# A change to a kernel

A Trainium2 kernel in raw Bass. Each change is traced through the code before it is run; then its result is given, and at the end why.

## The inputs

From the reference program:

~~~python
D_MODEL = 1024
BATCH = 1
SEQ = 512
DEPTH = 1
HEAD_DIM = 64
ATT_SLOTS = 8
DIL_PATTERNS = ((128, 1), (512, 4), (2048, 16))
N_DIL = 3
ATT_SUBHEADS = ATT_SLOTS * N_DIL
ATT_BLOCK = 128
ATT_Q = ATT_SUBHEADS * HEAD_DIM
ATT_KV = ATT_SLOTS * HEAD_DIM
ALIBI_MAX_EXP = 8.0
CONV_CH = 512
CONV_K = 31
MLSTM_HEADS = 4
MLSTM_DH = 128
MLSTM_W = MLSTM_HEADS * MLSTM_DH
MLSTM_CONV_K = 4
MLSTM_CHUNK = 128
N_BRANCH = 3
N_GROUPS_MOE = 4
EXPERTS_PER_GROUP = 8
N_EXPERTS = N_GROUPS_MOE * EXPERTS_PER_GROUP
TOP_K = 2
D_EXPERT = 256
MOE_BLOCK = 128
PLE_DIM = 256
EPS = 1e-6
SPLITS = (ATT_Q, ATT_KV, ATT_KV, 2 * CONV_CH, MLSTM_W, MLSTM_W, MLSTM_W, MLSTM_W,
          MLSTM_HEADS, MLSTM_HEADS, N_BRANCH * D_MODEL)
D_IN = sum(SPLITS)
SPLIT_IDX = tuple(int(c) for c in np.cumsum(SPLITS)[:-1])
kernel_name = "hybrid_dilated_conv_mlstm_hmoe"
~~~

The reference program's inputs, by name, type and shape:

~~~text
x: float32 [1, 512, 1024]
p: float32 [1, 1, 512, 256]
g_mix: float32 [1, 1024]
w_in: float32 [1, 1024, 8712]
conv_w: float32 [1, 31, 512]
conv_b: float32 [1, 512]
conv_ln_g: float32 [1, 512]
conv_ln_b: float32 [1, 512]
mlstm_conv_w: float32 [1, 4, 1024]
mlstm_conv_b: float32 [1, 1024]
mlstm_i_bias: float32 [1, 4]
mlstm_f_bias: float32 [1, 4]
w_br_att: float32 [1, 512, 1024]
w_br_conv: float32 [1, 512, 1024]
w_br_mlstm: float32 [1, 512, 1024]
w_out: float32 [1, 1024, 1024]
g_ffn: float32 [1, 1024]
w_router_g: float32 [1, 1024, 4]
b_router_g: float32 [1, 4]
w_router_e: float32 [1, 1024, 32]
b_router_e: float32 [1, 32]
w_exp_gate: float32 [1, 32, 1024, 256]
w_exp_up: float32 [1, 32, 1024, 256]
w_exp_down: float32 [1, 32, 256, 1024]
g_ple: float32 [1, 1024]
w_ple_gate: float32 [1, 1024, 1024]
w_ple_proj: float32 [1, 256, 1024]
g_final: float32 [1024]
~~~

## The kernel

This version passes the check below. Parts that the changes do not touch are left out, as marked.

~~~python
from contextlib import ExitStack
import numpy as np
import concourse.bass as bass
from concourse import mybir
F32 = mybir.dt.float32
F32R = mybir.dt.float32r
I32 = mybir.dt.int32
ALU = mybir.AluOpType
ACT = mybir.ActivationFunctionType
AXX = mybir.AxisListType.X
P = 128
D = 1024
SEQ = 512
T = SEQ // P
KD = D // P
# ... lines 16 to 45 left out
for _name, _n in (("ident", P), ("upper", P), ("ones", P), ("mean", P), ("causal", P),
# ... lines 47 to 51 left out
NCONST = _at
G_MIX, G_FFN, G_PLE, CONV_W, CONV_B, LN_G, LN_B, MCONV, EPS_COL, IF_BIAS, NCHAN = (
    0, 8, 16, 24, 148, 152, 156, 160, 200, 201, 202)
def constants():
# ... lines 56 to 60 left out
    put("ident", row == col)
# ... lines 62 to 86 left out
def build(nc, x, consts, chan, g_mix, r_bias, g_final, w_cm, w_tm, w_if, w_gate, w_branch, w_out,
          w_router, w_expert, w_pg, w_pp, pT, out):
    expert_rows = nc.dram_tensor("expert_rows", [2 * SEQ, D], F32, kind="Internal").ap()
    x2_rows = nc.dram_tensor("x2_rows", [SEQ, D], F32, kind="Internal").ap()
    bound_rows = nc.dram_tensor("bound_rows", [4 * SEQ], F32, kind="Internal").ap()
    with ExitStack() as ctx:
# ... lines 93 to 96 left out
        def sem(name):
            return ctx.enter_context(nc.semaphore(name))
        x_sb = sb("x_sb", [P, T, D])
        hT = sb("hT", [P, KD, SEQ])
        mT = sb("mT", [P, KD, SEQ])
        cst = sb("cst", [P, NCONST])
# ... lines 103 to 107 left out
        x_parts = parts_in("x_parts", "x_sb", [P, T * D])
# ... lines 109 to 117 left out
        def const(name, rows=P):
            at, n = _C[name]
            return cst[0:rows, at:at + n]
        ident, ones = const("ident"), const("ones")
# ... lines 122 to 165 left out
        xn = Place(4).take(T, D)
        gmix_row = Place(33).take(D)
# ... lines 168 to 180 left out
        ple_rows = [Place(at, memory).take(D) for at, memory in ((16, yflat), (20, yflat), (16, arena), (20, arena))]
        x_flat = x_sb[:, :, :].rearrange("p t d -> p (t d)")
        hT_flat = hT[:, :, :].rearrange("p k s -> p (k s)")
        up_w = [Place(16).take(4096), yflat[:, 0:4096]] + [Place(at).take(4096) for at in (48, 88, 0, 64)] + [hT_flat]
        down_w = [Place(32).take(2048), yflat[:, 4096:6144]] + [Place(at).take(2048) for at in (40, 112, 104)]\
            + [x_flat[:, 0:2 * D], x_flat[:, 2 * D:4 * D]]
# ... lines 187 to 195 left out
        work = cst[:, 5 * P:5 * P + 1792]
        xT = [work[:, b * 512:(b + 1) * 512].rearrange("p (k h s) -> p k h s", k=KD // 2, h=2) for b in range(2)]
        h_high, h_low = mT_parts, hT_parts
        wtm_high = x_parts[:, 0:3 * D].rearrange("p (k c) -> p k c", k=KD)
        w_if_high = x_parts[:, 0:KD * 36].rearrange("p (k c) -> p k c", k=KD)
        w_if_low_parts = Place(16, low_parts).take(KD, 36)
        cm_high = [cm_high_b, x_parts[:, 3 * D:4 * D]]
        gate_high = [x_parts[:, br * D:(br + 1) * D] for br in range(3)]
# ... lines 204 to 208 left out
        wb_high = [x_parts[:, 3 * D:3 * D + 512], x_parts[:, 3 * D + 512:4 * D], Place(30, y_parts).take(4 * P)]
# ... lines 210 to 212 left out
        pple_w = hT_flat[:, 0:2 * D].rearrange("p (k d) -> p k d", k=2)
        p_in = hT_flat[:, 2 * D:2 * D + 2 * SEQ].rearrange("p (k s) -> p k s", k=2)
        junk1, junk3 = bias_flat[:, 0:D], Place(72).take(D)
        junk2 = nc.alloc_sbuf_tensor_at("junk2", [P, 512], mybir.dt.bfloat16, offset=offset_of["cst"] + 4 * (5 * P + 1536))[:, :]
# ... lines 217 to 221 left out
        sg6 = Place(76).take(2, D)
        pl = Place(96)
        yk01, yk23 = pl.take(2, 2, D), Place(56).take(2, 2, D)
        yk = [yk01[:, 0], yk01[:, 1], yk23[:, 0], yk23[:, 1]]
        gfin_sb = Place(84).take(D)
# ... lines 227 to 230 left out
        x2_halves = x2_rows.rearrange("s (h c) -> (s h) c", h=2)
        expert_halves = expert_rows.rearrange("s (h c) -> (s h) c", h=2)
        GU, HT, Y, HIT, HIT_WEIGHT, OVER_HIT = (MM, S_1), S_4, (OUT, S_16), PA, S_16, PB
# ... lines 234 to 271 left out
        nmx = small[:, 38:40]
        den = small[:, 40:48]
        rden = small[:, 48:56]
        ucol = sb("ucol", [P, T, 4])
        ecol = sb("ecol", [P, T, 4])
        square_halves, mean_halves = small[:, 58:62], small[:, 62:66]
        last_mean = (small[:, 56:57], small[:, 57:58], ss4[:, T - 1:T])
        LAST_COLUMNS = (slice(0, 512), slice(512, 768), slice(768, D))
        slope_now = sb("slope_now", [P, 6])
        md = sb("md", [P, 2, T])
        x_loaded = [sem(f"x_loaded{t}") for t in range(T)]
        chan_loaded = sem("chan_loaded")
        ident_loaded = sem("ident_loaded")
        consts_loaded = sem("consts_loaded")
        w_if_then_down_loaded = sem("w_if_then_down_loaded")
        params_loaded = sem("params_loaded")
        cell_set = sem("cell_set")
        x_squared = sem("x_squared")
        rooted = sem("rooted")
        ln_root = sem("ln_root")
        dve_step = sem("dve_step")
        act_step = sem("act_step")
        x_normed = sem("x_normed")
        x_turned = sem("x_turned")
        gmix_then_rows_loaded = sem("gmix_then_rows_loaded")
        w_if_rounded = sem("w_if_rounded")
        w_if_split = sem("w_if_split")
        if_projected = sem("if_projected")
        gates_step = sem("gates_step")
        picked = sem("picked")
        routing_mm = sem("routing_mm")
        x2_spilled = sem("x2_spilled")
        prefix_ready = sem("prefix_ready")
        columns_read = sem("columns_read")
        bound_moved = sem("bound_moved")
        matrix_then_down_loaded = [sem(f"matrix_then_down_loaded{s}") for s in range(4)]
        cm_done = sem("cm_done")
        rounded = sem("rounded")
        h_rounded = sem("h_rounded")
        h_split = sem("h_split")
        cm_split = sem("cm_split")
        tm_split = sem("tm_split")
        gate_split = sem("gate_split")
        branch_rounded = sem("branch_rounded")
        branch_split = sem("branch_split")
        y_rounded = sem("y_rounded")
        y_split = sem("y_split")
        tm_loaded = sem("tm_loaded")
        tm_done = sem("tm_done")
# ... lines 321 to 395 left out
        rows_loaded = [sem(f"rows_loaded{t}") for t in range(T)]
# ... lines 397 to 403 left out
        pg_sig = sem("pg_sig")
        x4_ready = sem("x4_ready")
        x4_squared = sem("x4_squared")
        out_ready = sem("out_ready")
        stored = sem("stored")
        N_PARAMS = 2
        TM_AFTER = 6
        CONV_IN_UNIT = (15, 18, 21, 23, 25, 27, 29, 30, 31)
        CONV_LAST_ROUND = (15, 20, 25, 29, 31, 31, 31, 31, 31)
        OVER_KNOWN = 10
        SCATTERED = NEXP // ROWS * 16
        CM_ORDER = 8
        WO_ROUNDED = ROUNDS * (CM_ORDER + 1) + 3 * KD
        MERGED_ROUNDED, WO_REST_ROUNDED, PG_ROUNDED = (WO_ROUNDED + q * KD for q in (1, 2, 3))
        WO_SPLIT, MERGED_SPLIT, WO_REST_SPLIT, PG_SPLIT = (3 * KD + q * KD for q in range(4))
        MEMORY, ATTENTION = 0, 1
        takes_wait = sb("takes_wait", [1, 4])
        block = ctx.enter_context(nc.Block())
        @block.sync
        def _(sp):
            sp.dma_start(chn[:, :], chan).then_inc(chan_loaded, 16)
            for t in range(T):
                sp.dma_start(x_sb[:, t, :], x[t * P:(t + 1) * P, :]).then_inc(x_loaded[t], 16)
                if t == 0:
                    sp.dma_start(gmix_row, g_mix.partition_broadcast(P)).then_inc(gmix_then_rows_loaded, 16)
                    sp.dma_start(cst[:, 0:P], consts[:, 0:P]).then_inc(ident_loaded, 16)
            def column_weights(r, n):
                sp.wait_ge(cm_done, r * CM_ORDER + n + 1)
                sp.dma_start(wcm[:, n % 4, :], w_cm[r, n, :, :]).then_inc(matrix_then_down_loaded[n % 4], 16)
            column_weights(0, 0)
            sp.dma_start(w_if_low, w_if.rearrange("p (k c) -> p k c", k=KD)).then_inc(w_if_then_down_loaded, 16)
            for n in range(1, 4):
                column_weights(0, n)
            sp.dma_start(cst[:, P:], consts[:, P:]).then_inc(consts_loaded, 16)
            for dst, src in ((r_b[:, :], r_bias.partition_broadcast(P)), (wr_sb[:, :, :], w_router)):
                sp.dma_start(dst, src).then_inc(params_loaded, 16)
            def token_weights(r):
                sp.wait_ge(if_projected, 1)
                sp.dma_start(wtm, w_tm[r, :, :, :]).then_inc(tm_loaded, 16)
            column_weights(0, 4)
            token_weights(0)
            column_weights(0, 5)
            sp.wait_ge(prefix_ready, 6)
            sp.dma_start(bound_rows.rearrange("(h s) -> h s", h=4), rows[0:4, 2, :]).then_inc(bound_moved, 16)
            column_weights(0, 6)
            sp.wait_ge(bound_moved, 16)
            sp.dma_start(mb.rearrange("p h s -> p (h s)"), bound_rows.partition_broadcast(P)).then_inc(bound_moved, 16)
            column_weights(0, 7)
            for r in range(1, ROUNDS):
# ... lines 453 to 471 left out
            def up_weights_in_halves(n):
                for half in range(2):
                    part = slice(half * 2048, (half + 1) * 2048)
# ... lines 475 to 483 left out
            for t in range(T):
                if t == T - 1:
                    sp.wait_ge(branch_done, 3 * KD - 1)
                sp.dma_start(x_sb[:, t, :], x[t * P:(t + 1) * P, :]).then_inc(x_loaded[t], 16)
            down_weights(RING)
            up_weights(6)
            sp.wait_ge(merged, FREE + KD)
            for n in range(2):
                up_weights(n)
                down_weights(n)
            down_weights(2)
            down_weights(RING + 1)
            sp.wait_ge(x2_mm, T)
            up_weights(2)
            up_weights(3)
            def store_x2(t):
                sp.wait_ge(x2_ready, T + t + 1 + (t == T - 1))
                sp.dma_start(x2_rows[t * P:(t + 1) * P, :], x_sb[:, t, :]).then_inc(x2_spilled, 16)
            for t in range(T - 1):
                store_x2(t)
                if t == 1:
                    sp.wait_ge(x2_spilled, 2 * 16)
                    sp.wait_ge(x2_squared, T + 2)
# ... lines 507 to 513 stand in the diff
            up_weights_in_halves(5)
            sp.wait_ge(x2_spilled, T * 16)
            sp.wait_ge(x2_squared, 2 * T)
            sp.wait_ge(x2_turned, 2 * T + 1)
            down_weights(6)
            for n in range(RING, NEXP):
                if DOWN_RING <= n < IN_ORDER:
                    sp.wait_ge(down_done, n + 1 - DOWN_RING)
                    down_weights(n)
                sp.wait_ge(up_done, n + 1 - RING)
                up_weights(n)
                if n > IN_ORDER:
                    sp.wait_ge(down_done, n - DOWN_RING)
                    down_weights(n - 1)
            sp.wait_ge(down_done, NEXP - DOWN_RING)
            down_weights(NEXP - 1)
            def x2_row_back(t):
                sp.dma_start(x_sb[:, t, :], x2_rows[t * P:(t + 1) * P, :]).then_inc(rows_loaded[t], 16)
            sp.wait_ge(up_done, 28)
            sp.dma_start(pple_w, w_pp).then_inc(pw_loaded, 16)
            sp.dma_start(p_in, pT).then_inc(pw_loaded, 16)
            sp.dma_start(pg_w[0], w_pg[0, :, :]).then_inc(pg_loaded[0], 16)
            sp.wait_ge(down_done, 29)
            sp.dma_start(pg_w[1], w_pg[1, :, :]).then_inc(pg_loaded[1], 16)
            for t in range(2):
                x2_row_back(t)
            sp.wait_ge(routed, 1)
            n_over = sp.value_load(ctl[0:1, 0:1], min_val=0, max_val=MAX_OVER)
            for b in range(ROWS):
                sp.wait_ge(rows_scattered[b], SCATTERED)
            with sp.If(n_over > 0):
                with sp.Fori(0, MAX_OVER) as j:
                    with sp.If(j < n_over):
                        sp.wait_ge(down_done, NEXP + j)
                        e = sp.value_load(ctl[0:1, bass.ds(j + 1, 1)], min_val=0, max_val=NEXP - 1)
                        sp.dma_start(up_w[3], w_expert[e, :, 0:4096]).then_inc(ov_w, 16)
                        sp.dma_start(down_w[3], w_expert[e, :, 4096:6144]).then_inc(ov_w, 16)
                sp.wait_ge(ov_all, 1)
            for t in range(T):
                if t >= 2:
                    x2_row_back(t)
                if t == 0:
                    for cols, loaded in ((slice(0, 512), rows_loaded[0]), (slice(512, D), gmix_then_rows_loaded)):
                        for k in range(2):
                            sp.dma_start(yk[0][:, k, cols], expert_rows[k * SEQ:k * SEQ + P, cols]).then_inc(loaded, 16)
                    continue
                for k in range(2):
                    sp.dma_start(yk[t][:, k, :],
                                 expert_rows[k * SEQ + t * P:k * SEQ + (t + 1) * P, :]).then_inc(rows_loaded[t], 16)
                if t == 1:
                    sp.dma_start(gfin_sb, g_final.partition_broadcast(P)).then_inc(params_loaded, 16)
            for t in range(T - 1):
                sp.wait_ge(out_ready, t + 1)
                sp.dma_start(out[t * P:(t + 1) * P, :], x_sb[:, t, :]).then_inc(stored, 16)
            sp.wait_ge(x4_ready, T)
            sp.dma_start(out[(T - 1) * P:T * P, 0:512], x_sb[:, T - 1, 0:512]).then_inc(stored, 16)
            sp.wait_ge(out_ready, T)
            sp.dma_start(out[(T - 1) * P:T * P, 512:D], x_sb[:, T - 1, 512:D]).then_inc(stored, 16)
            sp.wait_ge(stored, (T + 1) * 16)
        @block.scalar
        def _(act):
            roots = [0]
            def root(dst, total, squared, count):
                roots[0] += 1
                act.wait_ge(squared, count)
                act.activation(dst, total, ACT.Sqrt, scale=1.0 / D, bias=chn[:, EPS_COL:EPS_COL + 1]).then_inc(rooted, 1)
# ... lines 580 to 582 left out
            for t in range(T):
# ... lines 584 to 586 left out
                act.activation(junk1, x_sb[:, t, :], ACT.Square, accum_out=ss[:, t:t + 1]).then_inc(x_squared, 1)
# ... lines 588 to 802 left out
                            round_gate((dt + 1) % 2, b)
                    if br == 0 and dt:
                        round_branch(dt, 2)
                    if br and dt and dt < KD - 1:
                        round_branch(dt + 1, br - 1)
                if dt == 0:
                    for br in range(2):
                        round_branch(1, br)
            for dt in range(KD):
                merged_rounding(dt)
            act.wait_ge(branch_done, 3 * KD)
            wo_rounding(1, 0, KD)
            for i in range(2 * T):
                t, total = i % T, (square_halves, ss2)[i // T]
                act.wait_ge(x2_ready, i + 1 + (i == 2 * T - 1))
                if i:
                    act.wait_ge(x2_squared, i)
                act.activation(junk2, x_sb[:, t, i // T * 512:(i // T + 1) * 512], ACT.Square,
                               accum_out=total[:, t:t + 1]).then_inc(x2_squared, 1)
                if i >= T:
                    act.wait_ge(x2_squared, i + 1)
# ... lines 824 to 829 stand in the diff
            act.activation(per[:, 0, 0, :], per[:, 0, 1, :], ACT.Exp).then_inc(act_step, 1)
            def gate_sigmoid(n, b2):
                act.wait_ge(up_done, n + 1)
                act.activation(sgx[b2], GU[b2][:, 0:P], ACT.Sigmoid, scale=table_w(1, n)).then_inc(gate_sig, 1)
            def hidden_copy(n, b2):
                act.wait_ge(h_turned, n + 1)
                act.activation(hx[b2], HT[:, 0:P].rearrange("p (j s) -> p j s", j=2), ACT.Copy).then_inc(hx_ready, 1)
            def scale_rows(n, b2, slot, scattered):
                act.wait_ge(down_done, n + 1)
                if scattered is not None:
                    act.wait_ge(rows_scattered[slot], scattered)
                act.activation(yr[slot], Y[b2][:, :], ACT.Copy, scale=table_w(0, n)).then_inc(y_scaled, 1)
            act.wait_ge(table_ready, 2)
            def round_pg(k):
                b, part = k // 4, slice(k % 4 * D, (k % 4 + 1) * D)
                if k % 4 == 0:
                    act.wait_ge(pg_loaded[b], 16)
                act.activation(pg_high[b][:, part], pg_w[b][:, part], ACT.Copy,
                               scale=chn[:, G_PLE + k:G_PLE + k + 1]).then_inc(rounded, 1)
            for n in range(NEXP + 1):
                if n:
# ... lines 851 to 881 left out
            for t in range(T):
# ... lines 883 to 887 left out
                act.activation(junk3, x_sb[:, t, :], ACT.Square, accum_out=ss3[:, t:t + 1]).then_inc(x3_squared, 1)
            root(rr3, ss3, x3_squared, T)
            act.wait_ge(tail_rstd, 1)
            for t in range(T - 1):
# ... lines 892 to 903 left out
                act.activation(sg6[:, t % 2], x_sb[:, t, :], ACT.Square, accum_out=ss4[:, t:t + 1]).then_inc(x4_squared, 1)
                root(rr4[:, t:t + 1], ss4[:, t:t + 1], x4_squared, t + 1)
            for piece, cols in enumerate(LAST_COLUMNS):
# ... lines 907 to 909 left out
                act.activation(sg6[:, 1, cols], (S_1, S_4, PA)[piece][:, 0:cols.stop - cols.start],
# ... lines 911 to 916 left out
            act.activation(x_sb[:, T - 1, 0:512], ple_rows[T - 1][:, 0:512], ACT.Copy, scale=rr4[:, T - 1:T]).then_inc(x4_ready, 1)
        @block.tensor
        def _(pe):
            def mm(out, lhsT, rhs, start=True, stop=True):
                return pe.matmul(out, lhsT, rhs, start=start, stop=stop)
            def split_product(out, high, low, rhs_high, rhs_low, first, last_one):
                mm(out, high, rhs_high, first, False)
                mm(out, high, rhs_low, False, False)
                return mm(out, low, rhs_high, False, last_one)
# ... lines 926 to 929 left out
            for t in range(T):
                pe.wait_ge(x_normed, t + 1)
                for half in range(2):
                    for k in range(4):
                        last = pe.transpose(turn_banks[t][half][:, k * P:(k + 1) * P],
                                            xn[:, t, (4 * half + k) * P:(4 * half + k + 1) * P], ident)
                    last.then_inc(x_turned, 1)
            def first_column_tile():
                pe.wait_ge(rounded, 1)
                pe.wait_ge(h_split, 1)
                for k in range(KD):
                    pe.wait_ge(h_rounded, 2 * T - 1 + k // 4)
                    mm(PA[:, :], cm_high[0][:, k * P:(k + 1) * P], h_high[:, k, :], k == 0, False)
                pe.wait_ge(cm_split, 1)
                for k in range(KD):
                    mm(PA[:, :], wcm_low[:, 0, k * P:(k + 1) * P], h_high[:, k, :], False, False)
                for k in range(KD):
                    pe.wait_ge(h_split, 2 * T - 1 + k // 4)
                    last = mm(PA[:, :], cm_high[0][:, k * P:(k + 1) * P], h_low[:, k, :], False, k == KD - 1)
# ... lines 949 to 955 left out
            def turn_columns():
                pe.wait_ge(act_step, 5)
                for q, row in enumerate((1, 4)):
                    for t in range(T):
                        last = pe.transpose(TR[:, (q * T + t) * 4:(q * T + t) * 4 + 4],
                                            rows[0:4, row, t * P:(t + 1) * P], ident[0:4, 0:4])
                last.then_inc(gates_step, 1)
            def column_tile(r, n):
                pe.wait_ge(cm_split, r * CM_ORDER + n + 1)
                pe.wait_ge(bank_read[n % 2], FREE + 6 * r + n // 2)
                for k in range(KD):
                    part = slice(k * P, (k + 1) * P)
# ... lines 968 to 970 left out
            def token_tile(r, u):
# ... lines 972 to 974 left out
                for k in range(KD):
                    part = slice(u * P, (u + 1) * P)
# ... lines 977 to 979 left out
            def scores(r, u):
# ... lines 981 to 984 left out
                for g, bank, keys, k0 in ((1, S_4, kT, 0), (2, S_16, k_swapped, 0), (0, S_1, kT, near)):
                    lo = (1 - s if g == 2 else s) * HEAD
                    n = (i + 1) * P - k0
                    last = mm(bank[:, 0:n], qT[lo:lo + HEAD, g, i * P:(i + 1) * P], keys[lo:lo + HEAD, k0:k0 + n])
                last.then_inc(scores_done, 1)
            def turn(r, u):
# ... lines 991 to 994 left out
                for j in range(u % 4 + 1):
                    last = pe.transpose(TR[:, j * P:(j + 1) * P], psm[:, u % 2, j * P:(j + 1) * P], ident)
                last.then_inc(probs_turned, 1)
            def pv(r, u):
# ... lines 999 to 1002 left out
                for j in range(i + 1):
                    last = mm(OUT[:, i * HEAD:(i + 1) * HEAD], pT_sb[:, u % 2, j * P:(j + 1) * P],
                              tmv[:, j, s * HEAD:(s + 1) * HEAD], j == 0, j == i)
                last.then_inc(pv_done, 1)
            def memory_scores(r, j):
# ... lines 1008 to 1012 left out
                mm(MM[:, 0:(T - j) * P], qk[:, 1, j * P:(j + 1) * P], qk[:, 0, j * P:]).then_inc(m_scores, 1)
            def conv_mean(bank, terms):
                for c in range(ROUNDS):
                    last = mm(bank[:, :], const("mean"), terms[:, c, :], c == 0, c == ROUNDS - 1)
                last.then_inc(ln_mm, 1)
            def merge_gate(dt, br, first=0, end=KD):
# ... lines 1019 to 1022 left out
                for k in range(first, end):
                    part = slice(k * P, (k + 1) * P)
# ... lines 1025 to 1028 left out
            def merge_branch(dt, br):
# ... lines 1030 to 1035 left out
                for k in range(4):
                    part = slice(k * P, (k + 1) * P)
# ... lines 1038 to 1074 left out
            def memory_out(r):
                pe.wait_ge(negmax_ready, r * 8 + 8)
                pe.wait_ge(m_weighted, (r + 1) * T)
                for i in range(T):
                    bank, at = (S_1, S_4)[i // 2], (i % 2) * (DH + 1)
                    for j in range(i + 1):
                        q0 = M_AT[j] + (i - j) * P
                        last = mm(bank[:, at:at + DH + 1], wms[:, q0:q0 + P], tmv[:, j, 2 * P:3 * P + 1], j == 0, j == i)
# ... lines 1083 to 1085 left out
            def memory_turn(r):
                pv(r, 7)
                pe.wait_ge(ym_ready, r + 1)
                for i in range(T):
                    last = pe.transpose(MM[:, i * P:(i + 1) * P], ym[:, i, :], ident)
                last.then_inc(ym_turned, 1)
            def attention_turn(r):
                pe.wait_ge(att_out, FREE + 2 * r + 2)
                for i in range(T):
                    last = pe.transpose(TR[:, i * P:(i + 1) * P], oatt[:, i, :], ident)
# ... lines 1096 to 1132 left out
            def project(i, first=0, end=3 * KD):
                half, tokens = i // T, slice(i % T * P, (i % T + 1) * P)
# ... lines 1135 to 1139 left out
                for n, (part, k) in list(enumerate(last_tile_last if i == 0 else by_part))[first:end]:
# ... lines 1141 to 1148 left out
                    last = mm(bank[:, :], (merged_high, merged_high, merged_low)[part][:, k, tokens],
# ... lines 1150 to 1153 left out
            def turn_rows(t, rows_ready, value, done, read):
                for half in range(2):
# ... lines 1156 to 1158 left out
                    for k in range(4):
                        last = pe.transpose((S_16, OUT)[half][:, k * P:(k + 1) * P],
                                            x_sb[:, t, (4 * half + k) * P:(4 * half + k + 1) * P], ident)
                    last.then_inc(done, 1)
            def turn_half(i):
                t, half = i % T, i // T
                for k in range(4):
# ... lines 1166 to 1170 left out
                    last = pe.transpose((S_16, OUT)[(i + (k // 2 if i == 2 * T - 1 else 0)) % 2][:, at * P:(at + 1) * P],
                                        x_sb[:, t, (4 * half + k) * P:(4 * half + k + 1) * P], ident)
                    if k == 3 or (k == 1 and i == 2 * T - 1):
                        last.then_inc(x2_turned, 1)
            def router(i):
                t, half = i % T, i // T
                for k in range(4):
                    if k % 2 == 0 and (k == 0 or i == 2 * T - 1):
                        pe.wait_ge(h2_ready, i + 1 + k // 2)
                    last = mm(logits_in(t, half), h2_piece[:, k, :], wr_sb[:, 4 * half + k, :],
# ... lines 1181 to 1191 left out
            for i in range(T + 1, 2 * T):
# ... lines 1193 to 1196 left out
                else:
                    project(i, 4, 8)
                    pe.wait_ge(picked, 2)
                    mm(RANKS, const("upper"), tmp[:, 0:2, :], True, False)
                    mm(RANKS[:, NEXP:], ones, tmp[:, 0, :], False, True).then_inc(routing_mm, 1)
# ... lines 1202 to 1204 left out
            def constant_products(count):
                for q in range(count):
                    mm(GU[1][:, 0:P], ident, ident)
# ... lines 1208 to 1211 left out
            def by_slot(bank, at, slots, entries, a, first, end):
                for side in range(2):
                    last = mm(bank[side * BLK:(side + 1) * BLK, at], slots[:, a, :], entries, first, end)
                return last
            for q in range(2):
                mm(LAST_RANKS, ones, tmp[:, q, :].unsqueeze(1).to_broadcast([P, 2, NEXP]), q == 0, False)
            pe.wait_ge(picked, 3)
            mm(LAST_RANKS[:, NEXP:], ones, tmp[:, 2, :], False, False)
            def hits(first, end, starts, stops):
                for k in range(2):
                    for t in range(first, end):
                        a = k * T + t
                        last = by_slot(HIT, slice(0, 2 * NEXP), slot_of, entries_ids[:, a, :, :], a,
# ... lines 1225 to 1230 left out
            mm(LAST_RANKS, const("upper"), tmp[:, 2:T, :], False, True).then_inc(routing_mm, 1)
# ... lines 1232 to 1234 left out
            for q in range(T):
                last = mm(TOTALS, ones, tmp[:, q, :], q == 0, q == T - 1)
            last.then_inc(routing_mm, 1)
            for q in range(5):
                mm(Y[0][:, :], ident, cst[:, 0:512])
            pe.wait_ge(slots_ready, 3)
            for a in range(2 * T):
                last = by_slot(HIT_WEIGHT, slice(0, 2 * NEXP), slot_of, entries_weight[:, a, :, :], a, a == 0, a == 2 * T - 1)
            last.then_inc(routing_mm, 1)
            def over_table():
                pe.wait_ge(slots_ready, 4)
                for a in range(2 * T):
                    last = by_slot(OVER_HIT, slice(0, 4 * OVER), over_slot, over_entries[:, a, :, :], a, a == 0, a == 2 * T - 1)
                last.then_inc(routing_mm, 1)
            def turn_block(n, slot, gathered, value, first=False):
# ... lines 1250 to 1252 left out
                for k in range(KD // 2):
                    last = pe.transpose(TR[:, k * P:(k + 1) * P], xr[slot][:, k * P:(k + 1) * P], ident)
                last.then_inc(rows_turned, 1)
            def up(n, b2, w, gu_free, between=None):
                pe.wait_ge(xT_ready, n + 1)
                gu_free()
                for k in range(KD):
                    if k == KD // 2 and between:
                        between()
                    for side in range(2):
                        last = mm(GU[b2][side * BLK:(side + 1) * BLK, 0:2 * P], xT[b2][:, k % 4, k // 4, :],
                                  w[:, k * 512 + side * 2 * P:k * 512 + (side + 1) * 2 * P], k == 0, k == KD - 1)
                last.then_inc(up_done, 1)
            def turn_hidden(n, b2):
                pe.wait_ge(h_swished, n + 1)
                pe.transpose(HT[:, 0:P], hs[b2], ident).then_inc(h_turned, 1)
            def down(n, b2, w, y_free):
                pe.wait_ge(hx_ready, n + 1)
                y_free()
                for j in range(2):
                    for side in range(2):
                        at = j * 1024 + side * 512
                        last = mm(Y[b2][side * BLK:(side + 1) * BLK, :], hx[b2][:, j, :], w[:, at:at + 512], j == 0, j == 1)
# ... lines 1276 to 1281 stand in the diff
                down(n, n % 2, down_w[n % DOWN_RING], nothing if n < 2 else lambda: pe.wait_ge(y_scaled, n - 1))
            for n in range(NEXP):
                pe.wait_ge(up_loaded[n % RING], (n // RING + 1 + (n % RING in (4, 5))) * 16)
                up(n, n % 2, up_w[n % RING], nothing if n < 2 else lambda: pe.wait_ge(h_swished, n - 1),
                   between=(lambda: turn_hidden(n - 1, (n - 1) % 2)) if n else None)
                if n + 1 < NEXP:
                    slot = (n + 1) % ROWS
                    turn_block(n + 1, slot, rows_gathered[slot], ((n + 1) // ROWS + 1) * 16)
                if n == 3:
                    over_table()
                if n:
                    expert_down(n - 1)
                if n == OVER_KNOWN:
                    pe.wait_ge(routed, 1)
                    n_over = pe.value_load(ctl[0:1, 0:1], min_val=0, max_val=MAX_OVER)
            turn_hidden(NEXP - 1, (NEXP - 1) % 2)
            expert_down(NEXP - 1)
            def ple(t):
                for half in range(2):
                    if t:
                        pe.wait_ge(ple_copied[half], t)
                    for k in range(2):
                        last = mm((PA, PB)[half][:, :], p_in[:, k, t * P:(t + 1) * P],
# ... lines 1305 to 1319 left out
            for t in range(T):
# ... lines 1321 to 1323 left out
                for half in range(2):
# ... lines 1325 to 1329 left out
                    bank, tokens = (PA, PB, S_1, S_4)[n % 4], slice(t * P, (t + 1) * P)
                    if n == 2 * T - 1:
                        break
                    def weights(parts, k):
                        at = (k % 4) * D + half * 512
                        return parts[k // 4][:, at:at + 512]
                    for k in range(KD):
                        mm(bank[:, :], h_high[:, k, tokens], weights(pg_high, k), k == 0, False)
# ... lines 1338 to 1341 left out
                    for k in range(KD):
                        mm(bank[:, :], h_low[:, k, tokens], weights(pg_high, k), False, False)
                    for k in range(KD):
                        if n == 0:
                            pe.wait_ge(gate_split, PG_SPLIT + k + 1)
                        last = mm(bank[:, :], h_high[:, k, tokens], weights(pg_low, k), False, k == KD - 1)
# ... lines 1348 to 1351 left out
            for at, bank in ((0, S_4), (256, PA)):
                by_weights = [(turned, parts, k) for turned, parts in ((h_high, pg_high), (h_low, pg_high), (h_high, pg_low))
                              for k in range(KD)]
                for m, (turned, parts, k) in enumerate(by_weights):
                    column = (k % 4) * D + 512 + at
                    last = mm(bank[:, 0:256], turned[:, k, (T - 1) * P:T * P], parts[k // 4][:, column:column + 256],
# ... lines 1358 to 1360 left out
        def _(dve):
# ... lines 1362 to 1380 left out
            def rstd(root, total, done=None, offset=EPS):
# ... lines 1382 to 1384 left out
                dve.tensor_scalar(total, total, 1.0 / D, offset, ALU.mult, ALU.add).then_inc(dve_step, 1)
                chain(dve.reciprocal(root, root))
                if root.shape[-1] == 1:
                    chain(dve.scalar_tensor_tensor(total, total, root, root, ALU.mult, ALU.mult))
                else:
                    chain(dve.tensor_tensor(total, total, root, ALU.mult))
                    chain(dve.tensor_tensor(total, total, root, ALU.mult))
                chain(dve.tensor_scalar(total, total, -0.5, 1.5, ALU.mult, ALU.add))
                last = dve.tensor_tensor(root, root, total, ALU.mult)
                if done:
                    last.then_inc(done[0], 1)
                    dve.wait_ge(*done)
                else:
                    chain(last)
            def normed_tile(t):
                dve.scalar_tensor_tensor(xn[:, t, :], x_sb[:, t, :], rr[:, t:t + 1], gmix_row, ALU.mult, ALU.mult)\
                   .then_inc(x_normed, 1)
            def h_remainder(t):
                for half in range(2):
                    dve.wait_ge(h_rounded, 2 * t + half + 1)
                    part = (slice(None), slice(4 * half, 4 * half + 4), slice(t * P, (t + 1) * P))
                    dve.tensor_tensor(h_low[part], turn_banks[t][half][:, :].rearrange("p (k s) -> p k s", k=4),
                                      h_high[part].bitcast(F32), ALU.subtract).then_inc(h_split, 1)
            rstd(rr[:, 0:1], ss[:, 0:1])
            dve.wait_ge(gmix_then_rows_loaded, 16)
            normed_tile(0)
            rstd(rr[:, 1:2], ss[:, 1:2])
            normed_tile(1)
            rstd(rr[:, 2:T], ss[:, 2:T])
            normed_tile(2)
            normed_tile(3)
            def low_part(high, low, weights, rounded_before, done):
                dve.wait_ge(rounded, rounded_before + 1)
                dve.tensor_tensor(low, weights, high.bitcast(F32), ALU.subtract).then_inc(done, 1)
            def cm_tile(r, n):
                low_part(cm_high[n % 2], wcm_low[:, n % 4, :], wcm[:, n % 4, :],
                         r * (CM_ORDER + 1) + n + (n > TM_AFTER), cm_split)
            def gate_tile(h, s, br):
                low_part(gate_high[br], wg_low[s][:, br, :], wg[s][:, br, :],
                         ROUNDS * (CM_ORDER + 1) + 3 * (2 * h + s) + br, gate_split)
            h_remainder(0)
            h_remainder(1)
            cm_tile(0, 0)
            h_remainder(2)
            h_remainder(3)
            dve.wait_ge(w_if_rounded, 1)
            dve.tensor_tensor(w_if_low_parts, w_if_low, w_if_high.bitcast(F32), ALU.subtract).then_inc(w_if_split, 1)
            cm_tile(0, 1)
            cm_tile(0, 2)
# ... lines 1434 to 1669 left out
            def add_x2(i):
# ... lines 1671 to 1675 left out
                for first, end in pieces:
                    part = x_sb[:, t, half * 512 + first:half * 512 + end]
# ... lines 1678 to 1700 left out
            def ranked(first, counts, ready):
                tiles = slice(first, first + 2)
# ... lines 1703 to 1745 left out
            dve.tensor_scalar(mean_halves, square_halves, 1.0 / D, EPS, ALU.mult, ALU.add).then_inc(mean_ready, 1)
# ... lines 1747 to 1848 left out
            def pg_remainder(k):
                b, part = k // 4, slice(k % 4 * D, (k % 4 + 1) * D)
                dve.wait_ge(rounded, PG_ROUNDED + k + 1)
                dve.scalar_tensor_tensor(pg_low[b][:, part], pg_w[b][:, part], chn[:, G_PLE + k:G_PLE + k + 1],
                                         pg_high[b][:, part].bitcast(F32), ALU.mult, ALU.subtract).then_inc(gate_split, 1)
            def ple_second_half(t):
                dve.wait_ge(ple_mm, 2 * t + 2)
                dve.tensor_copy(ple_rows[t][:, 512:D], PB[:, :]).then_inc(ple_copied[1], 1)
            for t in range(3):
                ple_second_half(t)
                if t < 2:
                    pg_remainder(2 * t)
                    pg_remainder(2 * t + 1)
            with dve.If(n_over > 0):
                with dve.Fori(0, MAX_OVER) as j:
                    with dve.If(j < n_over):
                        turned_block(NEXP + j, 0)
                        swiglu(NEXP + j, 0)
            def h3_remainder(t):
                for half in range(2):
                    dve.wait_ge(h_rounded, KD + 2 * t + half + 1)
                    part = (slice(None), slice(4 * half, 4 * half + 4), slice(t * P, (t + 1) * P))
                    dve.tensor_tensor(h_low[part], (S_16, OUT)[half][:, :].rearrange("p (k s) -> p k s", k=4),
                                      h_high[part].bitcast(F32), ALU.subtract).then_inc(h3_split, 1)
            for t in range(T):
                dve.wait_ge(rows_loaded[t], 48)
                for cols in (slice(0, D),) if t else (slice(0, 512), slice(512, D)):
                    if cols.start:
                        dve.wait_ge(gmix_then_rows_loaded, 48)
                    chain(dve.tensor_tensor(x_sb[:, t, cols], x_sb[:, t, cols], yk[t][:, 0, cols], ALU.add))
                    dve.tensor_tensor(x_sb[:, t, cols], x_sb[:, t, cols], yk[t][:, 1, cols], ALU.add).then_inc(x3_ready, 1)
                if t == 0:
                    ple_second_half(3)
                    h3_remainder(0)
                    for k in range(4, KD):
                        pg_remainder(k)
                if t == 1:
                    h3_remainder(1)
            rstd(rr3, ss3, (tail_rstd, 1))
            for t in range(T - 1):
                if t == T - 2:
                    h3_remainder(T - 1)
                for half in range(2):
                    cols = slice(half * 512, (half + 1) * 512)
                    dve.wait_ge(pg_sig, 2 * t + half + 1)
                    if t == 0:
                        dve.wait_ge(ple_copied[half], T)
                    chain(dve.tensor_tensor(ple_rows[t][:, cols], ple_rows[t][:, cols], sg6[:, t % 2, cols], ALU.mult))
                dve.tensor_tensor(x_sb[:, t, :], x_sb[:, t, :], ple_rows[t], ALU.add).then_inc(x4_ready, 1)
                if t == 0:
                    h3_remainder(2)
                rstd(rr4[:, t:t + 1], ss4[:, t:t + 1])
                if t == 0:
                    dve.wait_ge(params_loaded, (N_PARAMS + 1) * 16)
                dve.scalar_tensor_tensor(x_sb[:, t, :], x_sb[:, t, :], rr4[:, t:t + 1], gfin_sb[:, :],
                                         ALU.mult, ALU.mult).then_inc(out_ready, 1)
            t = T - 1
            for piece, cols in enumerate(LAST_COLUMNS):
                dve.wait_ge(pg_sig, 2 * T - 1 + piece)
                chain(dve.tensor_tensor(ple_rows[t][:, cols], ple_rows[t][:, cols], sg6[:, 1, cols], ALU.mult))
                chain(dve.tensor_tensor(x_sb[:, t, cols], x_sb[:, t, cols], ple_rows[t][:, cols], ALU.add))
                dve.tensor_tensor_reduce(out=sg6[:, 0, cols], in0=x_sb[:, t, cols], in1=x_sb[:, t, cols], scale=1.0 / D,
                                         scalar=last_mean[piece - 1] if piece else EPS, op0=ALU.mult, op1=ALU.add,
                                         accum_out=last_mean[piece]).then_inc(x4_squared, 1)
                if piece == 0:
                    chain(dve.tensor_tensor(ple_rows[t][:, cols], x_sb[:, t, cols], gfin_sb[:, cols], ALU.mult))
# ... lines 1915 to 1921 left out
            dve.scalar_tensor_tensor(x_sb[:, t, 512:D], x_sb[:, t, 512:D], rr4[:, t:t + 1], gfin_sb[:, 512:D],
                                     ALU.mult, ALU.mult).then_inc(out_ready, 1)
        @block.gpsimd
        def _(pool):
# ... lines 1926 to 1928 left out
            for r in range(ROUNDS):
                pool.wait_ge(sgo_ready, FREE + r)
                pool.tensor_copy(slope_now[:, :], cst[:, _C["slope"][0] + 6 * r:_C["slope"][0] + 6 * r + 6]).then_inc(slope_ready, 1)
                pool.wait_ge(slope_ready, r + 1)
                pool.tensor_tensor(takes_wait[:, 3:4], ones[0:1, 0:1], ones[0:1, 0:1], ALU.add)
                for s in range(2):
                    for g, (name, at, n) in enumerate((("dist1", 1024, 256), ("dist4", 0, 512), ("dist16", 512, 512))):
                        pool.tensor_scalar(bias[:, s, at:at + n], const(name),
                                           slope_now[:, 3 * s + g:3 * s + g + 1], None,
                                           ALU.mult).then_inc(bias_ready, 1)
                pool.wait_ge(qk_ready, 2 * (r + 1))
                pool.tensor_tensor(mbd.rearrange("p (t s) -> p t s", t=T),
                                   mb[:, r:r + 1, :].rearrange("p a (t s) -> p (a t) s", t=T),
                                   const("causal").unsqueeze(1).to_broadcast([P, T, P]), ALU.add).then_inc(mbd_ready, 1)
                for u in range(8):
                    i = u % 4
                    n, near = (i + 1) * P, min(i + 1, 2) * P
                    dst = psm[:, u % 2, :]
                    pool.wait_ge(exps_done, r * 8 + u + 1)
                    if u >= 2:
                        pool.wait_ge(probs_turned, r * 8 + u - 1)
                    pool.tensor_tensor(dst[:, 0:n], sc[:, u % 2, 0:n], sc[:, u % 2, n:2 * n], ALU.add).then_inc(pool_step, 1)
                    pool.wait_ge(pool_step, r * 8 + u + 1)
                    pool.tensor_tensor(dst[:, n - near:n], dst[:, n - near:n], sc[:, u % 2, 2 * n:2 * n + near],
                                       ALU.add).then_inc(probs_ready, 1)
            pool.wait_ge(table_ready, 1)
            pool.wait_ge(x2_spilled, T * 16)
            def take_wait(cell):
                pool.tensor_tensor(takes_wait[:, cell:cell + 1], ones[0:1, 0:1], ones[0:1, 0:1], ALU.add)
            def gather_rows(slot, token_halves, done):
                pool.indirect_dma_start(out=xr[slot], out_offset=None, in_=x2_halves,
                                        in_offset=bass.IndirectOffsetOnAxis(ap=token_halves, axis=0),
                                        bounds_check=2 * SEQ - 1, oob_is_err=False).then_inc(done, 16)
            def scatter_rows(slot, row_halves, done):
                pool.indirect_dma_start(out=expert_halves,
                                        out_offset=bass.IndirectOffsetOnAxis(ap=row_halves, axis=0),
                                        in_=yr[slot], in_offset=None, bounds_check=4 * SEQ - 1,
                                        oob_is_err=False).then_inc(done, 16)
            for n in range(ROWS):
                gather_rows(n, table[:, 0, n:n + 1], rows_gathered[n])
            for n in range(NEXP):
                slot = n % ROWS
                if n + ROWS < NEXP:
                    pool.wait_ge(rows_turned, n + 1)
                    gather_rows(slot, table[:, 0, n + ROWS:n + ROWS + 1], rows_gathered[slot])
                pool.wait_ge(y_scaled, n + 1)
                scatter_rows(slot, table[:, 1, n:n + 1], rows_scattered[slot])
                if n == OVER_KNOWN:
                    pool.wait_ge(routed, 1)
                    n_over = pool.value_load(ctl[0:1, 0:1], min_val=0, max_val=MAX_OVER)
# ... lines 1979 to 1996 left out
def layout(a):
# ... lines 1998 to 2002 left out
    cols = lambda at, n=P: w[:, :, at:at + n]
    swapped = lambda at: np.concatenate([cols(at + HEAD, HEAD), cols(at, HEAD)], -1)
    cm = [[(swapped if at == Q0 + 1024 else cols)(at + r * P)
           for at in (MQ0, MK0, CONV0 + CH, CONV0, Q0, Q0 + 512, Q0 + 1024, K0)] for r in range(ROUNDS)]
    w_if = np.zeros((P, KD, 36), np.float32)
    w_if[:, :, 0:4], w_if[:, :, 32:36] = cols(IF0, 4), cols(IF0 + 4, 4)
    tm = [np.concatenate([cols(V0 + r * P), cols(MO0 + r * P), cols(MV0 + r * P)], -1) for r in range(ROUNDS)]
    order = ((2, "w_br_mlstm"), (0, "w_br_att"), (1, "w_br_conv"))
    gate = [[cols(GATE0 + b * D + dt * P) for b, _ in order] for dt in range(KD)]
# ... lines 2012 to 2014 left out
    chan = [per(f("g_mix")), per(f("g_ffn")), per(f("g_ple"))]
    chan += [f("conv_w")[:, r * P:(r + 1) * P].T for r in range(ROUNDS)]
    chan += [per(f("conv_b")), per(f("conv_ln_g")), per(f("conv_ln_b"))]
    for r in range(ROUNDS):
        q, k = slice(r * P, (r + 1) * P), slice(CH + r * P, CH + (r + 1) * P)
# ... lines 2020 to 2026 left out
    experts = np.concatenate([
        gate_up.transpose(0, 2, 1, 4, 3, 5).reshape(NEXP, P, -1),
        f("w_exp_down").reshape(NEXP, 2, P, D).transpose(0, 2, 1, 3).reshape(NEXP, P, -1)], -1)
    return {k: c(v) for k, v in {
# ... lines 2031 to 2033 left out
        "g_mix": f("g_mix"),
# ... lines 2035 to 2048 left out
def kernel(**inputs):
# ... lines 2050 to 2058 left out
    args.append(nc.dram_tensor("out_0", (SEQ, D), F32, kind="ExternalOutput").ap())
    build(nc, *args)
    r = _run(nc, [{f"in_{n}": v for n, v in arrays.items()}], core_ids=[0])
    return r.results[0]["out_0"].reshape(1, SEQ, D)
~~~

## The check

Each version is built for the chip and then run in the instruction-level simulator with its race detector on. The run must end, and the outputs must be finite and agree with the reference within bounds. A version can fail by a data race, a semaphore race, a deadlock, NaN or inf, wrong values, a read of memory that it has not written, or a refusal by the build. The simulator fills memory that was never written with NaN and refuses most reads of bytes that still belong to an earlier tile. The race detector takes semaphore waits and drains, with what follows from them, as order. Queue order serves between TensorE's matmuls and transposes, except in the row-tile case below; on another engine it does not order a compute instruction's write after an earlier compute instruction's read, whatever the distance. It also counts as data races, when nothing orders them, two engines on one PSUM bank and 32-partition quadrant, reads included; two matmuls from different row tiles of one tiling mode into one bank and quadrant; and two Pool instructions in which different Q7 cores both read or both write the same 16 partitions, the cores being counted from each operand's start partition. A wait on an engine's compute instruction covers its earlier compute instructions. Most reads of SBUF or PSUM bytes last written under another tensor's name are refused, padding included.

## Change 1, to the kernel above

~~~diff
--- before.py
+++ after.py
@@ -507,7 +507,6 @@
                     sp.wait_ge(x2_turned, T + 2)
                     down_weights(5)
             sp.wait_ge(x2_mm, 2 * T)
-            store_x2(T - 1)
             down_weights(3)
             down_weights(4)
             up_weights_in_halves(4)
@@ -824,6 +823,7 @@
                     act.wait_ge(mean_ready, 1)
                     act.activation(rr2[:, t:t + 1], ss2[:, t:t + 1], ACT.Sqrt, scale=1.0 / D,
                                    bias=mean_halves[:, t:t + 1]).then_inc(rooted, 1)
+            act.dma_start(x2_rows[(T - 1) * P:T * P, :], x_sb[:, T - 1, :]).then_inc(x2_spilled, 16)
             act.wait_ge(picked, T)
             act.activation(t4[:, :, :], t4[:, :, :], ACT.Exp).then_inc(act_step, 1)
             act.wait_ge(picked, T + 2)
@@ -1276,6 +1276,8 @@
                 last.then_inc(down_done, 1)
             def nothing():
                 pass
+            for q in range(3):
+                mm(Y[0][:, :], ident, cst[:, 0:512])
             turn_block(0, 0, rows_gathered[0], 16, first=True)
             def expert_down(n):
                 pe.wait_ge(down_loaded[n % DOWN_RING], down_count(n))
~~~

### Trace

1. The diff, hunk by hunk.
 - SP loses `store_x2(T - 1)`: its wait on `x2_ready`, the read of `x_sb[:, 3, :]`, the write of `x2_rows` 384:512, and 16 on `x2_spilled`.
 - ACT gains the same copy after the `x2_squared` loop, also adding 16 to `x2_spilled`.
 - PE gains three matmuls, `mm(Y[0][:, :], ident, cst[:, 0:512])`, before `turn_block(0, ...)`.

2. Does ACT's copy see finished data? With T = 4 the removed call waited for `x2_ready` >= 4 + 3 + 1 + 1 = 9. ACT's loop at i = 7 runs `act.wait_ge(x2_ready, i + 1 + (i == 2 * T - 1))`, which is 9 as well, and the copy comes after it in ACT's stream. ACT's Squares only read `x_sb`, so they cannot conflict with a reading DMA. The source is closed by that wait. A plain f32 SBUF to DRAM copy from ACT is an HWDGE copy, which the Trainium skill's DMA page allows.

3. Are the users of the fourth store still covered? SP overwrites tiles 2 and 3 through `down_weights(6)` (`down_w[6]` is `x_flat[:, 2 * D:4 * D]`) after `sp.wait_ge(x2_spilled, T * 16)`. Four stores give exactly 64, so 64 needs all of them. Pool's gathers wait for 64 too. Both are sound, whichever queue supplied the increments.

4. What lost the `x2_ready` 9 wait on SP? `down_weights(3)`, `down_weights(4)`, `up_weights_in_halves(4)` and `up_weights_in_halves(5)` now follow only `sp.wait_ge(x2_mm, 2 * T)`. Their destinations are `Place(112)`, `Place(104)`, `Place(0)` and `Place(64)`. The PE's reads are covered by `x2_mm` = 8. The body of `add_x2` is partly left out, so a DVE read there cannot be judged. The printed part touches `x_sb`.

5. The remaining wait on `x2_spilled` is inside SP's loop at t = 1: `sp.wait_ge(x2_spilled, 2 * 16)`. Before the change:
 - t = 0: issue store 0, total at most 16.
 - t = 1: issue store 1, total at most 32, then wait for 32. Stores 2 and 3 were issued later on the same sequencer, so only stores 0 and 1 could meet it.
 After the change, ACT's store can add 16 as well. Store 0 plus ACT's store make 32 while store 1 is still reading `x_sb[:, 1, :]`. Intermediate mixtures of single engine increments reach 32 too.

6. Does anything hold ACT's store until SP has passed that wait? ACT needs `x2_ready` 9, `x2_squared` 8 and `mean_ready` 1. These come from DVE's additions and ACT's own Squares, which rest on `x2_mm` 8 from PE's `project(7)`. PE's projection reads merged rows and output weights, loaded earlier. What SP issues after the 32 wait is `down_weights(5)` and store 2. The printed PE code waits for expert weights only in the expert loop, after all projections. SP itself waits for `x2_mm` 8 only afterwards. No printed edge goes from SP's wait to ACT's DMA. The left-out lines of `add_x2` and `project` cannot be inspected, but nothing printed after SP's wait is a natural producer for them.

7. What would a false pass of 32 do? SP goes on to `x2_squared` 6 and `x2_turned` 6, then `down_weights(5)` writes `x_flat[:, 0:2 * D]`, tiles 0 and 1, while store 1 may be reading. The Trainium skill's DMA page warns of just this: two in-flight DMAs sharing a semaphore let a later one's completions fill the count, and completion is not in order. In time, ACT's store comes two projections after store 1, so numbers would probably stay right. Time is not order to the detector.

8. PE's additions: Y is `(OUT, S_16)`, so `Y[0]` is OUT. The five earlier filler matmuls already start a group in OUT before `slots_ready` 3. Between them and the new three, the printed PE work goes to HIT_WEIGHT, which is S_16. No printed DVE or ACT read of OUT starts before `down(0)`, which itself begins with start true. The output is 512 fp32, one bank. Columns 0:512 of `cst` lie below `work` at 640 and were loaded by `consts_loaded`; the earlier fillers read them too. No fault shows here.

9. Weighing: data sources, totals of 64 and the fillers hold. The wait for 32 can now be met by different sets of increments on two unordered queues. The semaphore race ranks first, with a data race second. The forecast is a semaphore race on `x2_spilled`.

Verdict before the run: it fails with a semaphore race (chance of passing: 8 in 100).

### Result

The version failed with a semaphore race.

~~~text
SemaphoreRace: Activation (I-1140) increments semaphore 124:x2_spilled from 48 to 64 and is not ordered after SP (I-207)'s wait for it >= 32, which can be met by SP (I-202) (incremented it to 16), SP (I-204) (incremented it to 32) and also by SP (I-204) (incremented it to 32) and this update: on hardware the wait may pass after either.
~~~

## Trying a fix

Steps 5 and 6 found it. SP's wait (I-207) counts stores 0 and 1 (I-202, I-204); ACT's I-1140, from the added `act.dma_start`, is ordered after neither them nor the wait. ACT must first wait for 32 on `x2_spilled`. The waits for 64 need all four stores.

~~~diff
--- before.py
+++ after.py
@@ -824,4 +824,5 @@
                     act.activation(rr2[:, t:t + 1], ss2[:, t:t + 1], ACT.Sqrt, scale=1.0 / D,
                                    bias=mean_halves[:, t:t + 1]).then_inc(rooted, 1)
+            act.wait_ge(x2_spilled, 2 * 16)
             act.dma_start(x2_rows[(T - 1) * P:T * P, :], x_sb[:, T - 1, :]).then_inc(x2_spilled, 16)
             act.wait_ge(picked, T)
~~~

ACT's increment now follows both increments that SP's wait counts. Store 2 follows SP's wait, so ACT's wait also counts only stores 0 and 1. The total stays 64, and no semaphore is added. Stores 0 and 1 need only `x2_ready` 5 and 6, so a deadlock is unlikely. What remains is a hidden race from left-out lines: the weight loads that lost the `x2_ready` 9 wait, or the fillers in OUT. Chance of passing: 87 in 100.

The patched version passed the check.

The run confirms that ACT's added wait clears the race and completes without deadlock; no chip ran the patched version. The patch cures the fault and keeps both parts of the change. It gives up issuing ACT's copy, and ACT's later work, before stores 0 and 1 land. "ACT must first wait" is too strong: a separate semaphore, with the waits for 64 adapted, would serve. "need only `x2_ready` 5 and 6" is false: on SP they also follow `sp.wait_ge(x2_mm, T)`.

## Why change 1 failed

An increment that a wait does not count is safe when ordered after the wait, or after the increments it counted. This is the detector's rule. Before the change, SP's program order put the last store behind the wait.

On a chip too the wait could pass early: the Trainium skill's DMA page says that two in-flight DMAs sharing a semaphore can fill a count early, and completion is not FIFO. The last store comes late, so it would be rare (not run).

The trace in hindsight. The right cause was reached: steps 5 and 6 decided it, and they hold. Step 5 left store 1 pending; the message's example leaves store 0 out, the same fault mirrored. Step 8 is false in "were loaded by `consts_loaded`": columns 0:128 come under `ident_loaded`, those from 128 on under `consts_loaded`. Steps 4 and 6 rested partly on left-out lines of `add_x2` and `project`. The result settles step 6's doubt about a hidden edge. The patched version keeps the filler matmuls in OUT and leaves the `x2_ready` 9 wait off SP, so both pass the check. The data race ranked second does not show there.

To carry over. When a DMA moves to another engine's queue but keeps its semaphore, check every intermediate wait on it, not only the final total: an earlier threshold may have relied on the old queue's program order to exclude that DMA.
